# A change to a kernel

A Trainium2 kernel in Tile. Each change is traced through the code before it is run; then its result is given, and at the end why.

## The inputs

From the reference program:

~~~python
D_MODEL = 1024
BATCH = 1
SEQ = 512
DEPTH = 2
HEAD_DIM = 64
N_HEADS = D_MODEL // HEAD_DIM
SB_HEADS = N_HEADS // 2
NSA_HEADS = N_HEADS - SB_HEADS
NSA_KV_GROUPS = 2
FOX_HEADS = N_HEADS
CMP_LEN = 32
CMP_STRIDE = 16
SEL_LEN = 64
SEL_TOP = 16
WINDOW = 512
N_BRANCH = 3
Q_BLOCK = 128
ROPE_THETA = 500000.0
ROT_DIM = HEAD_DIM // 4
D_FF = 256 * ((8 * D_MODEL // 3 + 255) // 256)
CONV_WIDTH = 3
NORM_EPS = 1e-6
N_EVEN = (DEPTH + 1) // 2
N_ODD = DEPTH // 2
SB_W = SB_HEADS * HEAD_DIM
NSA_QW = NSA_HEADS * HEAD_DIM
NSA_KVW = NSA_KV_GROUPS * HEAD_DIM
EVEN_SPLITS = (SB_W, SB_W, SB_W, NSA_QW) + (NSA_KVW,) * 6 + (NSA_HEADS * N_BRANCH,)
EVEN_IN = sum(EVEN_SPLITS)
FOX_W = FOX_HEADS * HEAD_DIM
ODD_SPLITS = (FOX_W, FOX_W, FOX_W, FOX_HEADS)
ODD_IN = sum(ODD_SPLITS)
kernel_name = 'hybrid_stickbreak_nsa_fox_convffn'
_drawn_inputs = setup_inputs
def setup_inputs(seed: int = 0) -> dict:
    key = jax.random.key(seed)
    k = jax.random.split(key, 17)
    def nrm(kk, shape, scale):
        return jax.random.normal(kk, shape, jnp.float32) * scale
    d = D_MODEL
    lc = CMP_LEN * HEAD_DIM
    return {
        'x': nrm(k[0], (BATCH, SEQ, d), 1.0),
        'attn_norm': 1.0 + nrm(k[1], (DEPTH, d), 0.02),
        'ffn_norm': 1.0 + nrm(k[2], (DEPTH, d), 0.02),
        'ev_w_in': nrm(k[3], (N_EVEN, d, EVEN_IN), d ** -0.5),
        'ev_cmp_pos_k': nrm(k[4], (N_EVEN, CMP_LEN, HEAD_DIM), 0.2),
        'ev_cmp_pos_v': nrm(k[5], (N_EVEN, CMP_LEN, HEAD_DIM), 0.2),
        'ev_cmp_w_k': nrm(k[6], (N_EVEN, lc, HEAD_DIM), lc ** -0.5),
        'ev_cmp_w_v': nrm(k[7], (N_EVEN, lc, HEAD_DIM), lc ** -0.5),
        'ev_w_out': nrm(k[8], (N_EVEN, SB_W + NSA_QW, d), (SB_W + NSA_QW) ** -0.5),
        'od_w_in': nrm(k[9], (N_ODD, d, ODD_IN), d ** -0.5),
        'od_b_f': 2.0 + nrm(k[10], (N_ODD, FOX_HEADS), 0.5),
        'od_w_out': nrm(k[11], (N_ODD, FOX_W, d), FOX_W ** -0.5),
        'ffn_w_in': nrm(k[12], (DEPTH, d, 2 * D_FF), d ** -0.5),
        'ffn_conv_w': nrm(k[13], (DEPTH, CONV_WIDTH, D_FF), CONV_WIDTH ** -0.5),
        'ffn_conv_b': nrm(k[14], (DEPTH, D_FF), 0.02),
        'ffn_w_out': nrm(k[15], (DEPTH, D_FF, d), D_FF ** -0.5),
        'final_norm': 1.0 + nrm(k[16], (d,), 0.02),
    }
def setup_inputs(seed=0):
    import zlib
    import numpy as np
    out = dict(_drawn_inputs(seed))
    spreads = {}
    factors = {'attn_norm': 3.165,
     'ffn_norm': 2.782,
     'ev_cmp_pos_k': 8.0,
     'ffn_conv_b': 4.187,
     'final_norm': 2.864}
    for name, (base, spread) in spreads.items():
        noise = np.random.default_rng([zlib.crc32(name.encode()), seed]).standard_normal(out[name].shape)
        drawn = base * np.exp(spread * noise) if base else spread * noise
        out[name] = jnp.asarray(drawn.astype(out[name].dtype))
    for name, factor in factors.items():
        out[name] = (out[name] * factor).astype(out[name].dtype)
    return out
~~~

## The kernel

This version passes the check below. Parts that the changes do not touch are left out, as marked.

~~~python
from contextlib import ExitStack
import numpy as np
import concourse.bass as bass
import concourse.tile as tile
from concourse import mybir
from concourse._compat import with_exitstack
F32 = mybir.dt.float32
F32R = mybir.dt.float32r
BF = mybir.dt.bfloat16
AF = mybir.ActivationFunctionType
ALU = mybir.AluOpType
AX = mybir.AxisListType
PSUM = bass.MemoryType.PSUM
P = 128
SEQ = 512
D = 1024
NK = D // P
NF = 22
NB = SEQ // P
NEG = -1.0e30
EPS = 1e-6
POFF = ({0: 0, 1: 512, 3: 896, 2: 1024}, {2: 1280, 0: 1536, 1: 2048, 3: 2432})
TGRP = (((0, 0),), ((0, 1), (0, 3)), ((0, 2), (1, 2)), ((1, 0),), ((1, 1), (1, 3)))
EOFF = [0, 128, 384, 768]
NPERM = [0, 4, 1, 5, 2, 6, 3, 7]
CORD = [0, 1, 4, 2, 5, 3, 6, 7]
class Fill:
    def __init__(self):
        self.q = []
    def add(self, *gens):
        self.q.extend([g, False] for g in gens)
    def _start(self, n):
        for it in self.q[:n]:
            if not it[1]:
                it[1] = True
                next(it[0])
    def step(self, n):
        while n > 0 and self.q:
            self._start(2)
            try:
                if next(self.q[0][0]) == "wait":
                    return
                n -= 1
            except StopIteration:
                self.q.pop(0)
    def all(self):
        while self.q:
            self.step(1)
    def get(self, d, key):
        while key not in d:
            self.step(1)
        return d[key]
def pipeline(pairs, fill, steps):
    p1 = p2 = None
    for n, h in enumerate(list(pairs) + [None, None]):
        s = [lambda: (h.S((3,)), h.S((2,))), lambda: h.N(2), lambda: (h.S((0, 1)), h.N(0))] if h is not None else [None] * 3
        t = [lambda k=k: p1.T(k) for k in range(5)] if p1 is not None else [None] * 5
        v = p2.V if p2 is not None else None
        xs = h.extra.S if h is not None and h.extra is not None else None
        xt = p1.extra.T if p1 is not None and p1.extra is not None else None
        if h is not None and h.slow:
            seq = [s[0], t[0], "fill", t[1], "fill", s[2], v, "fill", t[2], "fill", t[3], "fill", t[4], "fill", xt]
        else:
            seq = [s[0], t[0], "fill", s[1], s[2], v, t[1], "fill", xs, t[2], "fill", t[3], "fill", t[4], "fill", xt]
        f, nf, done, m = steps(n), seq.count("fill"), 0, 0
        for a in seq:
            if a == "fill":
                m += 1
                want = f * m // nf
                fill.step(want - done)
                done = want
            elif a is not None:
                a()
        p2, p1 = p1, h
@with_exitstack
def trunk(ctx, tc, A):
    nc = tc.nc
    pe, act, dve, pool, sp = nc.tensor, nc.scalar, nc.vector, nc.gpsimd, nc.sync
    EP = ctx.enter_context
    cp = EP(tc.tile_pool(name="cp", bufs=1))
    xp = EP(tc.tile_pool(name="xp", bufs=1))
    wp = EP(tc.tile_pool(name="wp", bufs=2))
    pp = EP(tc.tile_pool(name="pp", bufs=2, space=PSUM))
    def mm(out, l, r, st, sp_):
        pe.matmul(out, l, r, start=st, stop=sp_)
    def s_banks():
        return pp.tile([P, 2, SEQ], F32, tag="s", bufs=2, name="s")
    def s_bank():
        return s_banks()[:, 0]
    def table(last=None):
        if last is None:
            return act.preload_act_table_set("natural_log_exp_and_others").ins
        with tc.issue_after(last):
            return act.preload_act_table_set("natural_log_exp_and_others").ins
    silu = []
    X, XX = [], []
    def load_x(first=False):
        X.clear()
        XX.clear()
        for c in range(0, NK, 2):
            t = xp.tile([P, 2, SEQ], F32, tag=f"x{c // 2}", name=f"x{c // 2}")
            XX.append(t)
            for h in range(2):
                (act if first and c + h in (0, 2) else sp).dma_start(t[:, h], A["x"][c + h])
                X.append(t[:, h])
    def spare(n, shape, name, dt=F32):
        return xp.tile(shape, dt, tag=f"x{n}", name=name)
    XH = [xp.tile([P, SEQ], F32R, name=f"xh{c}") for c in range(NK)]
    XL = [xp.tile([P, SEQ], F32R, name=f"xl{c}") for c in range(NK)]
    ng = cp.tile([P, 5, NK], F32, name="ng")
    rstd = cp.tile([P, SEQ], F32, name="rstd")
    rtok = cp.tile([P, NB], F32, name="rtok")
    ident = cp.tile([P, P], F32, name="ident")
    maskb = []
    mk = cp.tile([P, SEQ], F32, name="mk")
    ones = cp.tile([P, P], F32, name="ones")
    conv = cp.tile([P, 2, NF, 4], F32, name="conv")
    mask32 = wp.tile([P, 2, 2, P], F32, tag="sq", bufs=2, name="mask32")
    def load_consts(pool0):
        maskb.append(pool0.tile([P, 2, 2, P], BF, name="maskb"))
        for t, n in ((ones, "ones"), (ident, "ident"), (mask32, "mask2"), (mk, "mk"), (conv, "conv")):
            sp.dma_start(t, A[n])
        pool.tensor_copy(maskb[0], mask32)
    def warm():
        z = wp.tile([P, SEQ], BF, tag="sq", bufs=2, name="zero")
        pool.memset(z, 0.0)
        ps = pp.tile([P, SEQ], F32, tag="t", bufs=1, name="t")
        for n in range(12):
            mm(ps, z[:, 0:P], z, n == 0, n == 11)
    def weights(src, shape, alloc=None, pieces=1):
        w = wp.tile(shape, F32, tag="wraw", bufs=2, name="wraw")
        if pieces > 1:
            h = wp.tile(shape, F32R, tag="whi", bufs=2, name="whi")
            l = wp.tile(shape, F32R, tag="wlo", bufs=2, name="wlo")
            n = shape[1] // pieces
            for c in range(0, shape[1], n):
                sp.dma_start(w[:, c:c + n], src[:, c:c + n])
            return h, l, w
        sp.dma_start(w, src)
        if alloc is not None:
            h, l = alloc(shape)
        else:
            h = wp.tile(shape, F32R, tag="whi", bufs=2, name="whi")
            l = wp.tile(shape, F32R, tag="wlo", bufs=2, name="wlo")
        act.copy(h, w)
        dve.tensor_sub(l, w, h.bitcast(F32))
        return h, l
    def unit(src, use, ps=None, hl=None):
        h, l = weights(src, [P, NK, P]) if hl is None else hl
        yield
        ps = pp.tile([P, SEQ], F32, tag="mm", bufs=2, name="mm") if ps is None else ps()
        for k in range(NK):
            mm(ps, h[:, k], XH[k], k == 0, False)
            mm(ps, l[:, k], XH[k], False, False)
            mm(ps, h[:, k], XL[k], False, k == NK - 1)
            if k == NK - 1:
                use(ps)
            yield
    def vgroup(srcs, n, use, allocs=(None, None)):
        ws = [weights(s, [P, NK // 2, n], a) for s, a in zip(srcs, allocs)]
        yield
        for tb in range(NB):
            t = slice(tb * P, tb * P + P)
            ps = pp.tile([P, SEQ], F32, tag="mm", bufs=2, name="mm")
            for k in range(NK):
                h, l = ws[k // 4]
                o = ps[:, 0:n]
                mm(o, XH[k][:, t], h[:, k % 4], k == 0, False)
                mm(o, XH[k][:, t], l[:, k % 4], False, False)
                mm(o, XL[k][:, t], h[:, k % 4], False, k == NK - 1)
                if k == NK - 1:
                    use(tb, ps)
                if k % 2 == 1:
                    yield
    ACC = [None]
    def squares(c, eng=pool):
        sq = wp.tile([P, SEQ], F32, tag="sq", bufs=2, name="sq")
        act.activation(sq, X[c], AF.Square)
        if c == 0:
            ACC[0] = cp.tile([P, SEQ], F32, tag="acc", name="acc")
            eng.tensor_copy(ACC[0], sq)
        else:
            eng.tensor_add(ACC[0], ACC[0], sq)
    def feed(c, layer):
        scale_x(c, layer)
        squares(c)
    def scale_x(c, layer):
        g = ng[:, layer, c:c + 1]
        act.activation(XH[c], X[c], AF.Copy, scale=g)
        dve.scalar_tensor_tensor(XL[c], X[c], g, XH[c].bitcast(F32), op0=ALU.mult, op1=ALU.subtract)
    eps = cp.tile([P, 1], F32, name="eps")
    pool.memset(eps, EPS)
    def inv_sqrt(r, ss, n):
        t = wp.tile([P, SEQ], F32, tag="sq", bufs=2, name="rs_t")
        u = wp.tile([P, SEQ], F32, tag="sq", bufs=2, name="rs_u")
        t, u = t[:, :n], u[:, :n]
        dve.tensor_scalar(t, ss, 1.0 / D, EPS, op0=ALU.mult, op1=ALU.add)
        act.activation(u, ss, AF.Ln, bias=eps, scale=1.0 / D)
        act.activation(r, u, AF.Exp, scale=-0.5)
        dve.tensor_mul(u, r, r)
        dve.scalar_tensor_tensor(u, t, -0.5, u, op0=ALU.mult, op1=ALU.mult)
        dve.scalar_tensor_tensor(r, u, 1.5, r, op0=ALU.add, op1=ALU.mult)
    def finish(fp, src, oh, ol):
# ... lines 204 to 206 left out
        for m in ms:
            own = lambda sh: tuple(fp.tile(sh, F32R, tag=f"{t}{sh[1]}", bufs=1, name=t) for t in ("fh", "fl"))
# ... lines 209 to 212 left out
        st = s_banks()
        def products(m, b, ps, ks):
            for k in ks:
                h, l = hw[m][k]
                o, t = ps[:, 0:width[b]], parts[b]
                mm(o, h, oh[k][:, t], k == 0, False)
                mm(o, l, oh[k][:, t], False, False)
                mm(o, h, ol[k][:, t], False, k == n - 1)
        def square(m, b, ps):
            t, w = parts[b], width[b]
            added.append(dve.tensor_add(X[m][:, t], X[m][:, t], ps[:, 0:w]).ins)
            sq = fp.tile([P, SEQ], F32, tag="sq2", bufs=4, name="sq")
            act.activation(sq[:, 0:w], X[m][:, t], AF.Square)
            return sq[:, 0:w]
        def scale(b, cs):
            t = parts[b]
            for c in cs:
                if c in ms:
                    dve.scalar_tensor_tensor(X[c][:, t], X[c][:, t], ng[:, 4, c:c + 1], rstd[:, t], op0=ALU.mult, op1=ALU.mult)
                else:
                    dve.tensor_mul(X[c][:, t], X[c][:, t], rstd[:, t])
                if c % 2 == 1:
                    (act if c in (1, 5) else sp).dma_start(A["out"][c - 1:c + 1, :, t].rearrange("c p s -> p c s"), XX[c // 2][:, :, t])
        sqs = {}
        added = []
        for b in range(2):
            for m in ms:
                ps = pp.tile([P, SEQ], F32, tag="mm", bufs=2, name="mm")
# ... lines 241 to 260 left out
    def norm_stats(tok):
        st = s_banks()
        ps, ps2 = st[:, 0], st[:, 1]
        mm(ps, ones, ACC[0], True, True)
        inv_sqrt(rstd, ps, SEQ)
        if tok:
            for tb in range(NB):
                mm(ps2[:, tb:tb + 1], ACC[0][:, tb * P:tb * P + P], ones[:, 0:1], True, True)
            inv_sqrt(rtok, ps2[:, :NB], NB)
    def evac(qp, ps, scale, tag, bufs):
        f = qp.tile([P, SEQ], F32, tag=tag, bufs=bufs, name=tag)
        if scale == 1.0:
            dve.tensor_mul(f, ps, rstd)
        else:
            dve.scalar_tensor_tensor(f, ps, scale, rstd, op0=ALU.mult, op1=ALU.mult)
        return f
    def put_v(vt, h0, nh, tb, ps, c0):
        src = ps[:, c0:c0 + nh * 64].rearrange("p (h d) -> p h d", d=64)
        act.activation(vt[:, h0:h0 + nh, tb], src, AF.Copy, scale=rtok[:, tb:tb + 1])
    HALF = (slice(0, 64), slice(64, 128))
    class Pair:
        slow = False
        def __init__(self, ap, q, k, vt, vh, get_o, first, last, bias=None, gate=None, extra=None, done=None):
            self.__dict__.update(locals())
            self.started = False
        def start(self):
            if self.started:
                return
            self.started = True
            self.q, self.k = self.q(), self.k()
            if self.bias is not None:
                self.bias = self.bias()
            self.e = self.ap.tile([P, 2, 1280], F32, tag="e", bufs=2, name="e")
            self.nm = self.ap.tile([P, 2, NB], F32, tag="nm", bufs=2, name="nm")
            self.dn = self.ap.tile([P, 2, NB], F32, tag="dn", bufs=2, name="dn")
        def scores(self, ii, more):
            self.start()
            ps = s_banks()
            for i in ii:
                w = P * (i + 1)
                o = EOFF[i] - EOFF[ii[0]]
                t = slice(i * P, i * P + P)
                for hd, r in enumerate(HALF):
                    mm(ps[:, hd, o:o + w], self.q[r, t], self.k[r, 0:w], True, more is None)
                if more is not None:
                    for hd, r in enumerate(HALF):
                        more(ps[:, hd, o:o + w], r, i)
            return ps
# ... lines 309 to 320 left out
        def N(self, b):
            dn = self.dn[:, :, b:b + 2]
            dve.reciprocal(dn, dn)
            if self.gate is not None:
                dve.tensor_mul(dn, dn, self.gate[:, :, b:b + 2])
            for i in (b + 1, b):
                for hd in range(2):
                    ei = self.e[:, hd, EOFF[i]:EOFF[i] + P * (i + 1)]
                    pool.tensor_scalar(ei, ei, self.dn[:, hd, i:i + 1], 1.0, op0=ALU.mult, op1=ALU.mult)
        def T(self, n):
            if n == 0:
                self.ph = self.ap.tile([P, 2560], F32, tag="ph", bufs=2, name="ph")
            ps = pp.tile([P, SEQ], F32, tag="t", bufs=1, name="t")
            for hd, j in TGRP[n]:
                for i in range(j, NB):
                    o = POFF[hd][j] - 512 * n + (i - j) * P
                    pe.transpose(ps[:, o:o + P], self.e[:, hd, EOFF[i] + j * P:EOFF[i] + j * P + P], ident)
            act.copy(self.ph[:, 512 * n:512 * n + 512], ps)
        def V(self):
            vt, o = self.vt(), self.get_o()
            for j in (0, 1, 3, 2):
                w = SEQ - j * P
                for hd, r in enumerate(HALF):
                    p0 = POFF[hd][j]
                    mm(o[r, j * P:SEQ], vt[:, self.vh + hd, j], self.ph[:, p0:p0 + w],
                       self.first and j == 0, self.last and j == 2)
            if self.done is not None:
                self.done(o)
    class SbPair(Pair):
        slow = True
        def S(self, ii):
            def more(ps, r, i):
                for n in range(2):
                    mm(ps[:, i * P:i * P + P], maskb[0][r, 0, n], maskb[0][r, 1, n], False, n == 1)
# ... lines 355 to 358 left out
            lt = self.ap.tile([P, 2, SEQ], F32, tag="lt", bufs=2, name="lt")
# ... lines 360 to 371 left out
        def N(self, b):
            pass
    def out_pair(of, oh, ol):
        act.copy(oh, of)
        dve.tensor_sub(ol, of, oh.bitcast(F32))
    def proj(m, srcs, oh, ol, use=None, ready=None):
        n = len(oh)
        ws = [(weights(src, [P, kn, P]), kn) for src, kn in srcs]
        yield
        while ready is not None and not ready():
            yield "wait"
        ps = pp.tile([P, SEQ], F32, tag="mm", bufs=2, name="mm")
        k = 0
        for (h, l), kn in ws:
            for kk in range(kn):
                mm(ps, h[:, kk], oh[k], k == 0, False)
                mm(ps, l[:, kk], oh[k], False, False)
                mm(ps, h[:, kk], ol[k], False, k == n - 1)
                k += 1
                if k == n:
                    dve.tensor_add(X[m], X[m], ps)
                    if use is not None:
                        use(m)
                yield
    def layer0():
        with ExitStack() as es:
            qp = es.enter_context(tc.tile_pool(name="qp0", bufs=2))
            ap = es.enter_context(tc.tile_pool(name="ap0", bufs=2))
            c0 = es.enter_context(tc.tile_pool(name="c0", bufs=1))
            rc = c0.tile([P, SEQ], F32, tag="rc", name="rc")
            rs = c0.tile([P, SEQ], F32, tag="rs", name="rs")
            OH = [c0.tile([P, SEQ], F32R, name=f"oh{c}") for c in range(4)]
            OL = [c0.tile([P, SEQ], F32R, name=f"ol{c}") for c in range(4)]
            def o_tiles(c):
                c = CORD.index(c)
                if c >= 4 and c % 2 == 0:
                    t = ap.tile([P, 4, SEQ], F32R, tag="vtA" if c == 4 else "vtB", bufs=1, name=f"o{c}")
                    for d in range(2):
                        OH.append(t[:, d])
                        OL.append(t[:, 2 + d])
                return OH[c], OL[c]
            gates = c0.tile([P, NB, 24], F32, name="gates")
            gate = c0.tile([P, 3, 8, NB], F32, name="gate")
            Q, K, VT = {}, {}, {}
            def rope(f):
                s = ap.tile([P, SEQ], F32, tag="swp", bufs=1, name="swp")
                pool.memset(s, 0.0)
                for b in (0, 64):
                    sp.dma_start(s[b:b + 8], f[b + 8:b + 16])
                    sp.dma_start(s[b + 8:b + 16], f[b:b + 8])
                dve.tensor_mul(f, f, rc)
                dve.tensor_mul(s, s, rs)
                dve.tensor_add(f, f, s)
            def q_use(key, rp):
                def use(ps):
                    f = evac(qp, ps, 0.125, "q", 3)
                    if rp:
                        rope(f)
                    Q[key] = f
                return use
            def k_use(key, rp, tag="k"):
                def use(ps):
                    f = evac(qp, ps, 1.0, tag, 2 if tag == "k" else 1)
                    if rp:
                        rope(f)
                    K[key] = f
                return use
            def v_use(key):
                def use(tb, ps):
                    if tb == 0:
                        tag = "vn" if key == "n" else "vt" + "AB"[key]
                        VT["new"] = ap.tile([P, 4, NB, 64], F32, tag=tag, bufs=1, name="vt")
                    put_v(VT["new"], 0, 4, tb, ps, 0)
                    if key == "n":
                        act.activation(gates[:, tb], ps[:, 256:280], AF.Exp, scale=nrt[:, tb:tb + 1])
                    if tb == NB - 1:
                        VT[key] = VT["new"]
                        if key == "n":
                            make_gates()
                return use
            U = A["wu0"]
            v_own = (lambda sh: (ap.tile(sh, F32R, tag="vhi", bufs=1, name="vhi"), ap.tile(sh, F32R, tag="vlo", bufs=1, name="vlo")), None)
            v_sp = [lambda sh, n=n: (spare(2 * n, sh, "vhi", F32R), spare(2 * n + 1, sh, "vlo", F32R)) for n in range(2)]
            def wv(g):
                a = A[f"wv0_{g}"]
                return [a[0], a[1]]
            OF = {}
            def new_o():
                o = pp.tile([P, SEQ], F32, tag="o", bufs=1, name="o")
                return o
            def pair_done(c):
                def done(o):
                    out_pair(o, *o_tiles(c))
                    OF[c] = True
                return done
            nrt = c0.tile([P, NB], F32, name="nrt")
            cm = c0.tile([P, NB, 32], F32, name="cm")
            cv = c0.tile([P, NB], F32, name="cv")
            fl = Fill()
            h, l, w = weights(U[0], [P, NK, P], pieces=4)
            act.dma_start(ng, A["ng"])
            load_x(True)
            table()
            warm()
# ... lines 476 to 482 left out
            def early_bank():
                if not early:
                    early.append(s_banks())
                early.append(True)
                return early[0][:, len(early) - 2]
            fl.add(unit(U[0], q_use(0, False), hl=(h, l)), unit(U[4], k_use(0, False)),
                   unit(U[1], q_use(1, False), early_bank), unit(U[5], k_use(1, False), early_bank),
                   vgroup(wv(0), 256, v_use(0), v_sp))
            fl._start(2)
            load_consts(c0)
            for c in range(NK):
                squares(c, dve)
            fl.step(NK - 1)
            fl._start(3)
            norm_stats(True)
            dve.tensor_scalar(nrt, rtok, -1.0, None, op0=ALU.mult)
            sp.dma_start(rc, A["ropec"])
            sp.dma_start(rs, A["ropes"])
            sp.dma_start(cm, A["cmask"])
            sp.dma_start(cv, A["cvalid"])
            fl.all()
            T2 = {}
            def c_use(key):
                def use(ps):
                    f = evac(qp, ps, 1.0, "k", 2)
                    t2 = spare(0 if key == "k" else 3, [P, 2, SEQ], "t2")
                    for g in range(2):
                        sp.dma_start(t2[0:64, g], f[g * 64:g * 64 + 64])
                        sp.dma_start(t2[64:128, g, 0:SEQ - 1], f[g * 64:g * 64 + 64, 1:SEQ])
                    pt = c0.tile([P, 16], F32, name="pos" + key)
                    sp.dma_start(pt, A["pos" + key])
                    wc = spare(1, [P, 16, 64], "wc")
                    sp.dma_start(wc, A["wc" + key])
                    gt = spare(2, [P, 16, 2, 31], "gt")
                    for g in range(2):
                        for half in range(2):
                            v = t2[:, g, half * 16:half * 16 + 496]
                            v = v.rearrange("p (c r two) -> p r c two", r=8, two=2)[:, :, :, 0]
                            b = pt[:, half * 8:half * 8 + 8].unsqueeze(2).to_broadcast([P, 8, 31])
                            dve.tensor_add(gt[:, half * 8:half * 8 + 8, g], v, b)
                    T2[key] = (gt, wc)
                return use
            def compress(key):
                yield
                gt, wc = T2[key]
                ps2 = pp.tile([P, SEQ], F32, tag="mm", bufs=2, name="mm")
                for lp in range(16):
                    gg = gt[:, lp].rearrange("p g c -> p (g c)")
                    if key == "k":
                        mm(ps2[0:64, 0:62], wc[:, lp], gg, lp == 0, lp == 15)
                    else:
                        mm(ps2[0:62, 0:64], gg, wc[:, lp], lp == 0, lp == 15)
                if key == "k":
                    kc = c0.tile([64, 2, 31], F32, name="kc")
                    dve.tensor_copy(kc.rearrange("p g c -> p (g c)"), ps2[0:64, 0:62])
                    ks = c0.tile([64, 62], F32, name="ks")
                    pool.memset(ks, 0.0)
                    kcf = kc.rearrange("p g c -> p (g c)")
                    sp.dma_start(ks[0:8], kcf[8:16])
                    sp.dma_start(ks[8:16], kcf[0:8])
                    tab = c0.tile([64, 2, 62], F32, name="ctab")
                    sp.dma_start(tab, A["ctab"])
                    dve.tensor_mul(kcf, kcf, tab[:, 0])
                    dve.tensor_mul(ks, ks, tab[:, 1])
                    dve.tensor_add(kcf, kcf, ks)
                    bd = c0.tile([P, 2, 32], F32, name="bd")
                    pool.memset(bd, 0.0)
                    for g in range(2):
                        sp.dma_start(bd[g * 64:g * 64 + 64, g, 0:31], kc[:, g])
                    T2["bd"] = bd
                else:
                    vc = c0.tile([64, 2, 64], F32R, name="vc")
                    act.copy(vc[0:62, 0], ps2[0:62, 0:64])
                    dve.tensor_sub(vc[0:62, 1], ps2[0:62, 0:64], vc[0:62, 0].bitcast(F32))
                    vz = c0.tile([P, 2, P], F32R, name="vz")
                    pool.memset(vz.bitcast(F32), 0.0)
                    for g in range(2):
                        c = slice(64 * g, 64 * g + 64)
                        for r, b in ((g * 32, 0), (64 + g * 32, 0), (g * 32, 1)):
                            sp.dma_start(vz[r:r + 31, b, c].bitcast(F32), vc[g * 31:g * 31 + 31, b].bitcast(F32))
                    T2["vz"] = vz
                yield
            def make_gates():
                g = gates.rearrange("p t c -> p (t c)")
                dve.tensor_scalar(g, g, 1.0, None, op0=ALU.add)
                dve.reciprocal(g, g)
                dve.tensor_copy(gate.rearrange("p b h t -> p t h b"),
                                gates.rearrange("p t (h b) -> p t h b", b=3))
            class Cmp:
                def __init__(self, p):
                    self.p = p
                def S(self):
                    p = self.p
                    qf = fl.get(Q, ("n", p))
                    ps = s_bank()
                    bd = fl.get(T2, "bd").rearrange("p h c -> p (h c)")
                    for i in range(NB):
                        mm(ps[:, i * 64:i * 64 + 64], qf[:, i * P:i * P + P], bd, True, True)
                    s = ap.tile([P, NB, 2, 32], F32, tag="cs", bufs=1, name="cs")
                    m = ap.tile([P, NB, 2], F32, tag="cmx", bufs=1, name="cmx")
                    z = ps[:, 0:256].rearrange("p (t h c) -> p t h c", h=2, c=32)
                    dve.tensor_tensor(s, z, cm.unsqueeze(2).to_broadcast([P, NB, 2, 32]), op=ALU.add)
                    dve.tensor_reduce(m, s, axis=AX.X, op=ALU.max)
                    dve.tensor_tensor(s, s, m.unsqueeze(3).to_broadcast([P, NB, 2, 32]), op=ALU.subtract)
                    act.activation(s, s, AF.Exp)
                    dve.tensor_reduce(m, s, axis=AX.X, op=ALU.add)
                    dve.reciprocal(m, m)
                    dve.tensor_mul(m, m, cv.unsqueeze(2).to_broadcast([P, NB, 2]))
                    dve.tensor_mul(m, m, gate[:, 0, 2 * p:2 * p + 2].rearrange("p h t -> p t h"))
                    dve.tensor_tensor(s, s, m.unsqueeze(3).to_broadcast([P, NB, 2, 32]), op=ALU.mult)
                    self.s = s
                def T(self):
                    pt = pp.tile([P, SEQ], F32, tag="t", bufs=1, name="t")
                    for i in range(NB):
                        pe.transpose(pt[0:64, i * P:i * P + P], self.s[:, i].rearrange("p h c -> p (h c)"), ident)
                    pc = ap.tile([P, SEQ], F32R, tag="pc", bufs=1, name="pc")
                    act.copy(pc[0:64], pt[0:64])
                    dve.tensor_sub(pc[64:128], pt[0:64], pc[0:64].bitcast(F32))
                    self.pc = pc
            def nsa_pairs(p):
                box = []
                cmp = Cmp(p)
                def first_o():
                    o = new_o()
                    vz = fl.get(T2, "vz")
                    for b in range(2):
                        mm(o, vz[:, b], cmp.pc, b == 0, False)
                    box.append(o)
                    return o
                for b, key in ((1, "s"), (2, "w")):
                    yield Pair(ap, lambda: fl.get(Q, ("n", p)), lambda key=key: fl.get(K, key), lambda: fl.get(VT, "n"),
                               2 * (b - 1), first_o if b == 1 else (lambda: box[0]), False, b == 2,
                               gate=gate[:, b, 2 * p:2 * p + 2], extra=cmp if b == 1 else None,
                               done=pair_done(4 + p) if b == 2 else None)
            qk = lambda p: (unit(U[p], q_use(p, False)), unit(U[4 + p], k_use(p, False)))
            nq = lambda p: unit(U[8 + p], q_use(("n", p), True))
            sb = [SbPair(ap, lambda p=p: fl.get(Q, p), lambda p=p: fl.get(K, p), lambda p=p: fl.get(VT, p // 2),
                         2 * (p % 2), new_o, True, True, done=pair_done(p)) for p in range(4)]
            nsa = [nsa_pairs(p) for p in range(4)]
            pairs = [sb[0], sb[1], *nsa[0], sb[2], *nsa[1], sb[3], *nsa[2], *nsa[3]]
            part = lambda m: proj(m, [(A["wo0"][m][:, 0:4], 4)], OH[:4], OL[:4], ready=lambda: all(c in OF for c in CORD[:4]))
            def mid():
                load_x()
                yield
                yield
            fl.add(unit(U[12], c_use("k")), nq(0), unit(U[14], k_use("s", True, "ks")), unit(U[13], c_use("v")),
                   compress("k"), vgroup(wv(2), 280, v_use("n"), v_own), compress("v"),
                   unit(U[15], k_use("w", True, "kw")), *qk(2), nq(1), mid(), vgroup(wv(1), 256, v_use(1), v_own),
                   *qk(3), nq(2), part(0), nq(3), *[part(m) for m in range(1, NK)])
            pipeline(pairs, fl, lambda n: (30, 30, 10, 10, 10, 12, 14, 8, 6, 8, 6, 6, 7, 7)[n])
            fl.all()
            fl.add(*[proj(m, [(A["wo0"][m][:, 4:8], 4)], OH[4:], OL[4:], lambda m: feed(m, 1)) for m in range(NK)])
            fl.all()
    layer0()
    def ffn(layer, nl, final):
        with ExitStack() as es:
            fp = es.enter_context(tc.tile_pool(name=f"fp{layer}", bufs=2))
            fl = Fill()
            for half in range(2):
                GH, GL = [], []
                def pair(c):
                    cw = conv[:, layer, c]
                    box = []
                    def use_a(ps):
                        a = fp.tile([P, SEQ], F32, tag="a", bufs=2, name="a")
                        t = fp.tile([P, SEQ], F32, tag="tt", bufs=2, name="tt")
                        box.append(t)
                        dve.tensor_mul(a, ps, rstd)
                        act.activation(t, a, AF.Identity, bias=cw[:, 3:4], scale=cw[:, 2:3])
                        dve.scalar_tensor_tensor(t[:, 2:], a[:, :SEQ - 2], cw[:, 0:1], t[:, 2:], op0=ALU.mult, op1=ALU.add)
                        dve.scalar_tensor_tensor(t[:, 1:], a[:, :SEQ - 1], cw[:, 1:2], t[:, 1:], op0=ALU.mult, op1=ALU.add)
                        silu.append(act.activation(t, t, AF.Silu).ins)
                    def use_b(ps):
                        b = fp.tile([P, SEQ], F32, tag="b", bufs=2, name="b")
                        dve.tensor_mul(b, ps, rstd)
                        dve.tensor_mul(b, b, box[0])
                        gh = fp.tile([P, SEQ], F32R, tag="gh", bufs=14, name="gh")
                        gl = fp.tile([P, SEQ], F32R, tag="gl", bufs=14, name="gl")
# ... lines 661 to 667 left out
                if not half:
                    fl.step(NK - 1)
                    norm_stats(False)
                fl.all()
                if half:
                    table(silu[-1])
                src = lambda m: [(A["wfo6"][layer, m, half], 6), (A["wfo5"][layer, m, half], 5)]
                use = (final if final else lambda m: feed(m, nl)) if half else None
                if half and final:
                    fl.add(*[proj(m, src(m), GH, GL, use) for m in range(NK - 2)])
                    fl.all()
                    finish(fp, src, GH, GL)
                    return
                fl.add(*[proj(m, src(m), GH, GL, use) for m in range(NK)])
                fl.all()
    ffn(0, 2, None)
    def layer1():
        with ExitStack() as es:
            qp = es.enter_context(tc.tile_pool(name="qp1", bufs=2))
            ap = es.enter_context(tc.tile_pool(name="ap1", bufs=2))
            c1 = es.enter_context(tc.tile_pool(name="c1", bufs=1))
            OH = [c1.tile([P, SEQ], F32R, name=f"oh{c}") for c in range(NK - 1)]
            OL = [c1.tile([P, SEQ], F32R, name=f"ol{c}") for c in range(NK - 1)]
            def o_tiles(c):
                if c == NK - 1:
                    OH.append(c1.tile([P, SEQ], F32R, tag="lf", name="oh7"))
                    OL.append(c1.tile([P, SEQ], F32R, tag="uo", name="ol7"))
                return OH[c], OL[c]
            bf = c1.tile([P, 16], F32, name="bf")
            sp.dma_start(bf, A["bf"])
            dp = es.enter_context(tc.tile_pool(name="dp", bufs=1, space=bass.MemoryType.DRAM))
            cd = dp.tile([16, SEQ], F32, name="cd")
            lf = c1.tile([P, NB, 16], F32, tag="lf", name="lf")
            uo = c1.tile([P, SEQ], F32, tag="uo", name="uo")
            sp.dma_start(uo, A["uo"])
            Q, K, VT = {}, {}, {}
            U = A["wu1"]
            def q_use(key):
                def use(ps):
                    Q[key] = evac(qp, ps, 0.125, "q", 3)
                return use
            def k_use(key):
                def use(ps):
                    K[key] = evac(qp, ps, 1.0, "k", 3)
                return use
            def v_use(g):
                def use(tb, ps):
                    if tb == 0:
                        VT["new"] = ap.tile([P, 4, NB, 64], F32, tag="vt", bufs=2, name="vt")
                    vt = VT["new"]
                    if tb == NB - 1:
                        VT[g] = vt
                    if g == 0:
                        y = c1.tile([P, 16], F32, name="fy")
                        ab = c1.tile([P, 16], F32, name="fab")
                        dve.scalar_tensor_tensor(y, ps[:, 256:272], rtok[:, tb:tb + 1], bf, op0=ALU.mult, op1=ALU.add)
                        act.activation(ab, y, AF.Abs)
                        act.activation(ab, ab, AF.Exp, scale=-1.0)
                        act.activation(ab, ab, AF.Ln, bias=1.0)
                        dve.tensor_scalar(y, y, 0.0, None, op0=ALU.min)
                        dve.tensor_sub(lf[:, tb], y, ab)
                    put_v(vt, 0, 4, tb, ps, 0)
                return use
            def wv(g):
                a = A[f"wv1_{g}"]
                return [a[0], a[1]]
            def cums():
                ps = s_bank()
                for tb in range(NB):
                    mm(ps[0:16, tb * P:SEQ], lf[:, tb], uo[:, 0:SEQ - tb * P], tb == 0, tb == NB - 1)
                cs = wp.tile([16, SEQ], F32, tag="sq", bufs=2, name="csum")
                act.activation(cs, ps[0:16], AF.Copy, scale=-1.0)
                sp.dma_start(cd, cs)
            CB = {}
            def gates(p):
                cb = ap.tile([P, 2, 1280], F32, tag="cb", bufs=2, name="cb")
                for i in reversed(range(NB)):
                    w = P * (i + 1)
                    sp.dma_start(cb[:, :, EOFF[i]:EOFF[i] + w],
                                 cd[2 * p:2 * p + 2, 0:w].unsqueeze(0).to_broadcast([P, 2, w]))
                    d = cb[:, :, EOFF[i] + w - P:EOFF[i] + w]
                    pool.tensor_tensor(d, d, mk[:, 384:512].unsqueeze(1).to_broadcast([P, 2, P]), op=ALU.add)
                CB[p] = cb
            fl = Fill()
            v_l1 = lambda sh: tuple(ap.tile([P, NK // 2, 272], F32R, tag=t, bufs=1, name=t)[:, :, 0:sh[2]] for t in ("vhi", "vlo"))
# ... lines 753 to 761 left out
            OF = {}
            def new_o():
                o = pp.tile([P, SEQ], F32, tag="o", bufs=1, name="o")
                return o
            def pair_done(c):
                def done(o):
                    out_pair(o, *o_tiles(c))
                    OF[c] = True
                return done
# ... lines 771 to 777 left out
            def bias(p):
                if p < 7:
                    gates(p + 1)
                return CB.pop(p)
# ... lines 782 to 786 left out
    def last(m):
        squares(m)
        act.activation(X[m], X[m], AF.Copy, scale=ng[:, 4, m:m + 1])
    ffn(1, 4, last)
def _units(w):
    k, n = w.shape
    return np.ascontiguousarray(w.reshape(k // P, P, n // P, P).transpose(2, 1, 0, 3))
def _vg(w):
    n = w.shape[1]
    return np.ascontiguousarray(w.reshape(2, 4, P, n).transpose(0, 2, 1, 3))
def _consts():
    f = np.float32
    inv = (f(500000.0) ** (-(np.arange(8, dtype=f) * f(2.0) / f(16)))).astype(f)
    def rope(pos):
        ang = (pos.astype(f)[:, None] * inv[None, :]).astype(f)
        c, s = np.cos(ang).astype(f), np.sin(ang).astype(f)
        C = np.ones((64, len(pos)), f)
        S = np.zeros((64, len(pos)), f)
        C[0:8], C[8:16] = c.T, c.T
        S[0:8], S[8:16] = -s.T, s.T
        return C, S
    C, S = rope(np.arange(SEQ))
# ... lines 809 to 816 left out
    return dict(
# ... lines 818 to 822 left out
        ropec=np.concatenate([C, C], 0), ropes=np.concatenate([S, S], 0),
        ctab=np.ascontiguousarray(np.stack([np.concatenate([c2, c2], 1), np.concatenate([s2, s2], 1)], 1)),
        cmask=cmask, cvalid=(tok >= 31).astype(f),
    )
def layout(inp):
    i = {k: np.asarray(v) for k, v in inp.items()}
    a = _consts()
    a["x"] = i["x"][0].T.reshape(NK, P, SEQ)
    norms = [i["attn_norm"][0], i["ffn_norm"][0], i["attn_norm"][1], i["ffn_norm"][1], i["final_norm"]]
    a["ng"] = np.stack(norms).reshape(5, NK, P).transpose(2, 0, 1)
    w = i["ev_w_in"][0]
    o = np.cumsum([0, 512, 512, 512, 512] + [128] * 6 + [24])
    sq, sk, sv, nq, kc, vc, ksl, vsl, kwn, vwn, g = [w[:, o[n]:o[n + 1]] for n in range(11)]
    nq = nq.reshape(D, 8, 64)[:, NPERM].reshape(D, 512)
    g = g.reshape(D, 8, 3)[:, NPERM].reshape(D, 24)
    a["wu0"] = _units(np.concatenate([sq, sk, nq, kc, vc, ksl, kwn], 1))
    for n, v in enumerate((sv[:, :256], sv[:, 256:], np.concatenate([vsl, vwn, g], 1))):
        a[f"wv0_{n}"] = _vg(v)
    wo = i["ev_w_out"][0].reshape(16, 64, D)
    wo = wo[list(range(8)) + [8 + h for h in NPERM]].reshape(NK, P, D)
    a["wo0"] = _units(wo[CORD].reshape(D, D))
    for n, key in (("k", "ev_cmp_pos_k"), ("v", "ev_cmp_pos_v")):
        a["pos" + n] = i[key][0].reshape(16, P).T
        a["wc" + n] = i["ev_cmp_w_" + n][0].reshape(16, P, 64).transpose(1, 0, 2)
    w = i["od_w_in"][0]
    a["wu1"] = _units(w[:, :2048])
    v = w[:, 2048:3072]
    a["wv1_0"] = _vg(np.concatenate([v[:, :256], w[:, 3072:3088]], 1))
    for g in range(1, 4):
        a[f"wv1_{g}"] = _vg(v[:, g * 256:g * 256 + 256])
    a["bf"] = np.broadcast_to(i["od_b_f"][0][None, :], (P, 16))
    a["wo1"] = _units(i["od_w_out"][0])
    fi = i["ffn_w_in"].reshape(2, NK, P, 2, NF, P)
    a["wfi"] = fi.transpose(0, 4, 3, 2, 1, 5).reshape(2, 2 * NF, P, NK, P)
    fo = i["ffn_w_out"].reshape(2, 2, 11, P, NK, P).transpose(0, 4, 1, 3, 2, 5)
    a["wfo6"], a["wfo5"] = fo[:, :, :, :, :6], fo[:, :, :, :, 6:]
    cw = np.concatenate([i["ffn_conv_w"], i["ffn_conv_b"][:, None]], 1)
    a["conv"] = cw.reshape(2, 4, NF, P).transpose(3, 0, 2, 1)
    return {k: np.ascontiguousarray(v) for k, v in a.items()}
def kernel(**inputs):
# ... lines 863 to 866 left out
    A = {n: nc.dram_tensor(n, a.shape, mybir.dt.from_np(a.dtype), kind="ExternalInput").ap() for n, a in arrays.items()}
    A["out"] = nc.dram_tensor("out", (NK, P, SEQ), F32, kind="ExternalOutput").ap()
# ... lines 869 to 873 left out
~~~

## The check

Each version is built for the chip and then run in the instruction-level simulator with its race detector on. The run must end, and the outputs must be finite and agree with the reference within bounds. A version can fail by a data race, a semaphore race, a deadlock, NaN or inf, wrong values, a read of memory that it has not written, or a refusal by the build. The simulator fills memory that was never written with NaN and refuses most reads of bytes that still belong to an earlier tile. Tile gives a tile its slot at its first write; tiles of one tag take their slots in the order in which the code first writes them, while other ready work may be reordered; a deadlock over slots is found when the kernel is built.

## Change 1, to the kernel above

~~~diff
--- before.py
+++ after.py
@@ -23,7 +23,6 @@
 TGRP = (((0, 0),), ((0, 1), (0, 3)), ((0, 2), (1, 2)), ((1, 0),), ((1, 1), (1, 3)))
 EOFF = [0, 128, 384, 768]
 NPERM = [0, 4, 1, 5, 2, 6, 3, 7]
-CORD = [0, 1, 4, 2, 5, 3, 6, 7]
 class Fill:
     def __init__(self):
         self.q = []
@@ -128,10 +127,10 @@
         for n in range(12):
             mm(ps, z[:, 0:P], z, n == 0, n == 11)
     def weights(src, shape, alloc=None, pieces=1):
+        wide = lambda pool, dt, tag, bufs: pool.tile([P, shape[1], -(-shape[2] // 32) * 32], dt, tag=tag, bufs=bufs, name=tag)[:, :, 0:shape[2]]
         w = wp.tile(shape, F32, tag="wraw", bufs=2, name="wraw")
         if pieces > 1:
-            h = wp.tile(shape, F32R, tag="whi", bufs=2, name="whi")
-            l = wp.tile(shape, F32R, tag="wlo", bufs=2, name="wlo")
+            h, l = wide(wp, F32R, "whi", 2), wide(wp, F32R, "wlo", 2)
             n = shape[1] // pieces
             for c in range(0, shape[1], n):
                 sp.dma_start(w[:, c:c + n], src[:, c:c + n])
@@ -140,8 +139,7 @@
         if alloc is not None:
             h, l = alloc(shape)
         else:
-            h = wp.tile(shape, F32R, tag="whi", bufs=2, name="whi")
-            l = wp.tile(shape, F32R, tag="wlo", bufs=2, name="wlo")
+            h, l = wide(wp, F32R, "whi", 2), wide(wp, F32R, "wlo", 2)
         act.copy(h, w)
         dve.tensor_sub(l, w, h.bitcast(F32))
         return h, l
@@ -278,6 +276,7 @@
         src = ps[:, c0:c0 + nh * 64].rearrange("p (h d) -> p h d", d=64)
         act.activation(vt[:, h0:h0 + nh, tb], src, AF.Copy, scale=rtok[:, tb:tb + 1])
     HALF = (slice(0, 64), slice(64, 128))
+    SM = [None]
     class Pair:
         slow = False
         def __init__(self, ap, q, k, vt, vh, get_o, first, last, bias=None, gate=None, extra=None, done=None):
@@ -291,8 +290,8 @@
             if self.bias is not None:
                 self.bias = self.bias()
             self.e = self.ap.tile([P, 2, 1280], F32, tag="e", bufs=2, name="e")
-            self.nm = self.ap.tile([P, 2, NB], F32, tag="nm", bufs=2, name="nm")
-            self.dn = self.ap.tile([P, 2, NB], F32, tag="dn", bufs=2, name="dn")
+            self.nm = SM[0].tile([P, 2, NB], F32, tag="nm", bufs=2, name="nm")
+            self.dn = SM[0].tile([P, 2, NB], F32, tag="dn", bufs=2, name="dn")
         def scores(self, ii, more):
             self.start()
             ps = s_banks()
@@ -396,22 +395,22 @@
     def layer0():
         with ExitStack() as es:
             qp = es.enter_context(tc.tile_pool(name="qp0", bufs=2))
+            c0 = es.enter_context(tc.tile_pool(name="c0", bufs=1))
             ap = es.enter_context(tc.tile_pool(name="ap0", bufs=2))
-            c0 = es.enter_context(tc.tile_pool(name="c0", bufs=1))
+            sm = SM[0] = es.enter_context(tc.tile_pool(name="sm0", bufs=1))
             rc = c0.tile([P, SEQ], F32, tag="rc", name="rc")
             rs = c0.tile([P, SEQ], F32, tag="rs", name="rs")
             OH = [c0.tile([P, SEQ], F32R, name=f"oh{c}") for c in range(4)]
             OL = [c0.tile([P, SEQ], F32R, name=f"ol{c}") for c in range(4)]
             def o_tiles(c):
-                c = CORD.index(c)
                 if c >= 4 and c % 2 == 0:
                     t = ap.tile([P, 4, SEQ], F32R, tag="vtA" if c == 4 else "vtB", bufs=1, name=f"o{c}")
                     for d in range(2):
                         OH.append(t[:, d])
                         OL.append(t[:, 2 + d])
                 return OH[c], OL[c]
-            gates = c0.tile([P, NB, 24], F32, name="gates")
-            gate = c0.tile([P, 3, 8, NB], F32, name="gate")
+            gates = sm.tile([P, NB, 24], F32, name="gates")
+            gate = sm.tile([P, 3, 8, NB], F32, name="gate")
             Q, K, VT = {}, {}, {}
             def rope(f):
                 s = ap.tile([P, SEQ], F32, tag="swp", bufs=1, name="swp")
@@ -464,9 +463,9 @@
                     out_pair(o, *o_tiles(c))
                     OF[c] = True
                 return done
-            nrt = c0.tile([P, NB], F32, name="nrt")
-            cm = c0.tile([P, NB, 32], F32, name="cm")
-            cv = c0.tile([P, NB], F32, name="cv")
+            nrt = sm.tile([P, NB], F32, name="nrt")
+            cm = sm.tile([P, NB, 32], F32, name="cm")
+            cv = sm.tile([P, NB], F32, name="cv")
             fl = Fill()
             h, l, w = weights(U[0], [P, NK, P], pieces=4)
             act.dma_start(ng, A["ng"])
@@ -509,7 +508,7 @@
                     for g in range(2):
                         sp.dma_start(t2[0:64, g], f[g * 64:g * 64 + 64])
                         sp.dma_start(t2[64:128, g, 0:SEQ - 1], f[g * 64:g * 64 + 64, 1:SEQ])
-                    pt = c0.tile([P, 16], F32, name="pos" + key)
+                    pt = sm.tile([P, 16], F32, name="pos" + key)
                     sp.dma_start(pt, A["pos" + key])
                     wc = spare(1, [P, 16, 64], "wc")
                     sp.dma_start(wc, A["wc" + key])
@@ -533,28 +532,28 @@
                     else:
                         mm(ps2[0:62, 0:64], gg, wc[:, lp], lp == 0, lp == 15)
                 if key == "k":
-                    kc = c0.tile([64, 2, 31], F32, name="kc")
+                    kc = sm.tile([64, 2, 31], F32, name="kc")
                     dve.tensor_copy(kc.rearrange("p g c -> p (g c)"), ps2[0:64, 0:62])
-                    ks = c0.tile([64, 62], F32, name="ks")
+                    ks = sm.tile([64, 62], F32, name="ks")
                     pool.memset(ks, 0.0)
                     kcf = kc.rearrange("p g c -> p (g c)")
                     sp.dma_start(ks[0:8], kcf[8:16])
                     sp.dma_start(ks[8:16], kcf[0:8])
-                    tab = c0.tile([64, 2, 62], F32, name="ctab")
+                    tab = sm.tile([64, 2, 62], F32, name="ctab")
                     sp.dma_start(tab, A["ctab"])
                     dve.tensor_mul(kcf, kcf, tab[:, 0])
                     dve.tensor_mul(ks, ks, tab[:, 1])
                     dve.tensor_add(kcf, kcf, ks)
-                    bd = c0.tile([P, 2, 32], F32, name="bd")
+                    bd = sm.tile([P, 2, 32], F32, name="bd")
                     pool.memset(bd, 0.0)
                     for g in range(2):
                         sp.dma_start(bd[g * 64:g * 64 + 64, g, 0:31], kc[:, g])
                     T2["bd"] = bd
                 else:
-                    vc = c0.tile([64, 2, 64], F32R, name="vc")
+                    vc = sm.tile([64, 2, 64], F32R, name="vc")
                     act.copy(vc[0:62, 0], ps2[0:62, 0:64])
                     dve.tensor_sub(vc[0:62, 1], ps2[0:62, 0:64], vc[0:62, 0].bitcast(F32))
-                    vz = c0.tile([P, 2, P], F32R, name="vz")
+                    vz = sm.tile([P, 2, P], F32R, name="vz")
                     pool.memset(vz.bitcast(F32), 0.0)
                     for g in range(2):
                         c = slice(64 * g, 64 * g + 64)
@@ -578,8 +577,8 @@
                     bd = fl.get(T2, "bd").rearrange("p h c -> p (h c)")
                     for i in range(NB):
                         mm(ps[:, i * 64:i * 64 + 64], qf[:, i * P:i * P + P], bd, True, True)
-                    s = ap.tile([P, NB, 2, 32], F32, tag="cs", bufs=1, name="cs")
-                    m = ap.tile([P, NB, 2], F32, tag="cmx", bufs=1, name="cmx")
+                    s = sm.tile([P, NB, 2, 32], F32, tag="cs", bufs=1, name="cs")
+                    m = sm.tile([P, NB, 2], F32, tag="cmx", bufs=1, name="cmx")
                     z = ps[:, 0:256].rearrange("p (t h c) -> p t h c", h=2, c=32)
                     dve.tensor_tensor(s, z, cm.unsqueeze(2).to_broadcast([P, NB, 2, 32]), op=ALU.add)
                     dve.tensor_reduce(m, s, axis=AX.X, op=ALU.max)
@@ -619,17 +618,17 @@
             sb = [SbPair(ap, lambda p=p: fl.get(Q, p), lambda p=p: fl.get(K, p), lambda p=p: fl.get(VT, p // 2),
                          2 * (p % 2), new_o, True, True, done=pair_done(p)) for p in range(4)]
             nsa = [nsa_pairs(p) for p in range(4)]
-            pairs = [sb[0], sb[1], *nsa[0], sb[2], *nsa[1], sb[3], *nsa[2], *nsa[3]]
-            part = lambda m: proj(m, [(A["wo0"][m][:, 0:4], 4)], OH[:4], OL[:4], ready=lambda: all(c in OF for c in CORD[:4]))
+            pairs = sb + [h for n in nsa for h in n]
+            part = lambda m: proj(m, [(A["wo0"][m][:, 0:4], 4)], OH[:4], OL[:4], ready=lambda: 3 in OF)
             def mid():
                 load_x()
                 yield
                 yield
-            fl.add(unit(U[12], c_use("k")), nq(0), unit(U[14], k_use("s", True, "ks")), unit(U[13], c_use("v")),
-                   compress("k"), vgroup(wv(2), 280, v_use("n"), v_own), compress("v"),
-                   unit(U[15], k_use("w", True, "kw")), *qk(2), nq(1), mid(), vgroup(wv(1), 256, v_use(1), v_own),
-                   *qk(3), nq(2), part(0), nq(3), *[part(m) for m in range(1, NK)])
-            pipeline(pairs, fl, lambda n: (30, 30, 10, 10, 10, 12, 14, 8, 6, 8, 6, 6, 7, 7)[n])
+            fl.add(*qk(2), vgroup(wv(1), 256, v_use(1), v_own), *qk(3), unit(U[12], c_use("k")), nq(0),
+                   unit(U[14], k_use("s", True, "ks")), compress("k"), vgroup(wv(2), 280, v_use("n"), v_own),
+                   unit(U[13], c_use("v")), unit(U[15], k_use("w", True, "kw")), compress("v"),
+                   nq(1), mid(), part(0), part(1), nq(2), part(2), part(3), nq(3), *[part(m) for m in range(4, NK)])
+            pipeline(pairs, fl, lambda n: (20, 25, 25, 25, 10, 8, 8, 8, 8, 8, 8, 8, 8, 8)[n])
             fl.all()
             fl.add(*[proj(m, [(A["wo0"][m][:, 4:8], 4)], OH[4:], OL[4:], lambda m: feed(m, 1)) for m in range(NK)])
             fl.all()
@@ -686,6 +685,7 @@
             qp = es.enter_context(tc.tile_pool(name="qp1", bufs=2))
             ap = es.enter_context(tc.tile_pool(name="ap1", bufs=2))
             c1 = es.enter_context(tc.tile_pool(name="c1", bufs=1))
+            sm = SM[0] = es.enter_context(tc.tile_pool(name="sm1", bufs=1))
             OH = [c1.tile([P, SEQ], F32R, name=f"oh{c}") for c in range(NK - 1)]
             OL = [c1.tile([P, SEQ], F32R, name=f"ol{c}") for c in range(NK - 1)]
             def o_tiles(c):
@@ -693,7 +693,7 @@
                     OH.append(c1.tile([P, SEQ], F32R, tag="lf", name="oh7"))
                     OL.append(c1.tile([P, SEQ], F32R, tag="uo", name="ol7"))
                 return OH[c], OL[c]
-            bf = c1.tile([P, 16], F32, name="bf")
+            bf = sm.tile([P, 16], F32, name="bf")
             sp.dma_start(bf, A["bf"])
             dp = es.enter_context(tc.tile_pool(name="dp", bufs=1, space=bass.MemoryType.DRAM))
             cd = dp.tile([16, SEQ], F32, name="cd")
@@ -718,8 +718,8 @@
                     if tb == NB - 1:
                         VT[g] = vt
                     if g == 0:
-                        y = c1.tile([P, 16], F32, name="fy")
-                        ab = c1.tile([P, 16], F32, name="fab")
+                        y = sm.tile([P, 16], F32, name="fy")
+                        ab = sm.tile([P, 16], F32, name="fab")
                         dve.scalar_tensor_tensor(y, ps[:, 256:272], rtok[:, tb:tb + 1], bf, op0=ALU.mult, op1=ALU.add)
                         act.activation(ab, y, AF.Abs)
                         act.activation(ab, ab, AF.Exp, scale=-1.0)
@@ -839,8 +839,7 @@
     for n, v in enumerate((sv[:, :256], sv[:, 256:], np.concatenate([vsl, vwn, g], 1))):
         a[f"wv0_{n}"] = _vg(v)
     wo = i["ev_w_out"][0].reshape(16, 64, D)
-    wo = wo[list(range(8)) + [8 + h for h in NPERM]].reshape(NK, P, D)
-    a["wo0"] = _units(wo[CORD].reshape(D, D))
+    a["wo0"] = _units(wo[list(range(8)) + [8 + h for h in NPERM]].reshape(D, D))
     for n, key in (("k", "ev_cmp_pos_k"), ("v", "ev_cmp_pos_v")):
         a["pos" + n] = i[key][0].reshape(16, P).T
         a["wc" + n] = i["ev_cmp_w_" + n][0].reshape(16, P, 64).transpose(1, 0, 2)
~~~

### Trace

1. Hunks in order.
- `CORD` is removed; `o_tiles` indexes by `c`; the host `wo0` loses the `CORD` permutation.
- `weights`: "whi"/"wlo" are allocated with the last dim rounded up to 32.
- `nm`, `dn` and the small tiles (`gates`, `gate`, `nrt`, `cm`, `cv`, `pt`, `kc`, `ks`, `tab`, `bd`, `vc`, `vz`, `cs`, `cmx`, `bf`, `fy`, `fab`) move to new pools `sm0`/`sm1`; `c0` opens before `ap0`.
- `pairs` becomes sb0..sb3, then s0, w0, .. s3, w3; `part` is ready on `3 in OF`.
- The fill order and step budgets change. Tags touched: "q" (3), "k" (2), "vtA", "vtB", "vn", "vhi"/"vlo", x0..x3, "wraw"/"whi"/"wlo" (2), PSUM "mm" (2), "o" (1), "t" (1).

2. `wide`. Default callers pass last dims 128, 256, 272 or 280. 128 and 256 are unchanged; 280 becomes 288, so the slot is 4·288·4 = 4608 bytes against 4480. `h` and `l` are written and read through the same `[:, :, 0:shape[2]]` view, so the pad is never read. Growth is 128 bytes a slot.

3. Output chunk order. `pair_done(p)` runs for sb0..3 (c = 0..3), then w0..w3 (c = 4..7). c = 4 appends OH[4], OH[5]; c = 6 appends OH[6], OH[7]. Host rows are heads 0..7, then 8+NPERM, so chunk c holds the pair written at c. `wo0[m][:, 0:4]` meets OH[:4], the sb outputs, finished in order 0..3, so `3 in OF` implies all four. o4 takes "vtA" at n = 7, after sb1.V (n = 3); o6 takes "vtB" after sb3.V (n = 5). Consistent.

4. `SM[0]` is set at the head of `layer0` and `layer1`, before any `Pair.start`. The layer 1 pair construction is left out. Moved tiles keep their writers.

5. Step costs. `_start` consumes the first yield of queue entries 0 and 1 (the weight load). After that a unit costs 8 steps, a vgroup 16, `compress` 1, `mid` 1, `part` 4. A `use` runs inside the last step; the pop happens on the next call. Cumulative ends: q2 8, k2 16, vg1 32, q3 40, k3 48, ck 56, nq0 64, ks 72, compress k 73, vgn 89, cv 97, kw 105, compress v 106, nq1 114, mid 115, part0 119, part1 123, nq2 131, part2 135, part3 139, nq3 147, part4..7 163.

6. Pipeline by hand, five fills a trip.
- n=0: 0→20. n=1: →45, sb0.T. Q2 (8) is the third "q" slot. K2 (16) reuses K0's slot; sb0 scores are issued in n=0 without fill dependence on it. Q3 (40) reuses Q0; K3 (48) reuses K1, whose scores are issued by then.
- n=2: sb2 starts, →70; sb0.V needs VT[0], present. ck (56) takes K2's slot: sb2's last `S((0, 1))` comes after two fills (55), so it precedes. nq0 (64) takes Q1's slot.
- n=3: sb3, →95. VT[1] was finished at 32. vgn ends at 89 with `make_gates`.
- n=4: s0 needs Q("n",0) at 64 and K["s"] at 72, both present. First fill →97, cv (K3's slot; sb3 scores done in n=3). `N(2)` reads `gate`, written at 89. `cmp0.S` needs `bd` (73). Ends at 105, kw done. sb2.V runs.
- n=5: w0 finds K["w"]. Budget 8 splits 1,2,1,2,2. First fill: 106, compress v gives `vz`. sb3.V sets OF[3]. →113. `cmp0.T` at the end.
- n=6: s1 start calls `fl.get(Q, ("n", 1))`, one step →114.

7. Does `load_x` in `mid` run before compress v has read its spares? `load_x()` precedes the first yield, so it runs when `mid` becomes entry 1. At step 106 the queue is [compress v, nq1, mid]: kw is popped, `_start(2)` starts nq1, and compress v runs its matmuls on `gt` (x2) and `wc` (x1). On step 107 compress v is popped and `mid` starts. The new x tiles therefore wait only on readers already issued. No cycle.

8. Spare tags for key "v". cv's `t2` takes x3 (earlier `vlo` of the first vgroup, long read), `wc` x1 and `gt` x2, whose key "k" readers ran at 73, before 97. The order is now ck, compress k, cv, compress v. `t2[64:128, g, 511]` is unwritten; the largest index read is 16 + 30·16 + 14 = 510.

9. "vhi"/"vlo" with bufs=1. vg1 now has 256 columns first, vgn 280 second; the tag is sized to the larger. vgn's load starts at step 73 at the latest, vg1's matmuls ended at 32. The second half uses "whi". Queue entry 0 as vgroup holds one "whi" slot and entry 1 the other: two live. When a vgroup is entry 1, the running unit holds one and the vgroup takes the other; the next entry starts only after the pop. vgn as entry 1 beside compress k needs one. Never three live.

10. "vtB" for VT[1] is first used by vg1, "vn" by vgn, each with no earlier holder. `VT["new"]` is set by one vgroup at a time.

11. Can a "wait" spin for ever? `fl.get` loops `step(1)`; if part0 were at the head before OF[3], an `fl.get` of a key behind it would hang the trace. part0 reaches the head after step 115, in n=6; OF[3] was set in n=5. part0 is started (weights only) earlier, and `ready` is tested only at the head. Closed. `X[m]` in `proj` is read after `mid` refilled `X`; `OH[:4]` has four entries from the start.

12. Later trips. n=6: 114→122; s0.V calls `first_o` with `vz` and `cmp0.pc` present. n=7: →130, w0.V. n=8: s2 gets nq2, →131, then →139. nq2 takes Q3's slot? "q" order is Q0, Q1, Q2, Q3, nq0, nq1, nq2, nq3: nq1 follows Q2, nq2 follows Q3, nq3 follows nq0, all past their last score. n=9: →147, nq3 done for s3 at n=10. n=10, 11: →163. All parts end before the second `proj` round, which adds into X[m] after them.

13. "o" bufs=1 and `Cmp` tiles. V order is sb3 (n=5), s0 (6), w0 (7), s1 (8); s_p opens `o`, w_p closes it with `out_pair` before s_{p+1} allocates. Per p, `cmp.S` is at n=4+2p, `cmp.T` at 5+2p, the read of `pc` at 6+2p. `cs` is read at 5+2p before the next write at 6+2p; the next `pc` write is at 7+2p. One slot suffices for each.

14. Space. The same tiles exist in other pools; at most 512 bytes a partition are added by `wide`, and only if a 272- or 280-wide load sets the slot. The total cannot be formed from the printed lines. Pool order changes addresses; the float32r operands stay element-aligned, as the Trainium skill's "SBUF — State Buffer" requires a start at a multiple of the element size.

15. Weighing. No fault follows from the printed lines. The riskiest new access is `load_x` in `mid` taking x1/x2 near compress v; `nq(1)` standing between `compress("v")` and `mid()` delays the load until those matmuls are issued. The residual risk is SBUF space at build. The forecast is a pass.

Verdict before the run: it passes the check (chance of passing: 80 in 100).

### Result

The version passed the check.

## Why change 1 passed

A near version read memory that it had not written, or went out of bounds:

~~~text
RuntimeError: Attempt to read data for sbuf tensor gate_116 (id: 42) accessed memory that's uninitialized
~~~

From that version to this one:

~~~diff
--- before.py
+++ after.py
@@ -626,8 +626,8 @@
                 yield
             fl.add(*qk(2), vgroup(wv(1), 256, v_use(1), v_own), *qk(3), unit(U[12], c_use("k")), nq(0),
-                   unit(U[14], k_use("s", True, "ks")), compress("k"), unit(U[13], c_use("v")),
-                   unit(U[15], k_use("w", True, "kw")), compress("v"), vgroup(wv(2), 280, v_use("n"), v_own),
+                   unit(U[14], k_use("s", True, "ks")), compress("k"), vgroup(wv(2), 280, v_use("n"), v_own),
+                   unit(U[13], c_use("v")), unit(U[15], k_use("w", True, "kw")), compress("v"),
                    nq(1), mid(), part(0), part(1), nq(2), part(2), part(3), nq(3), *[part(m) for m in range(4, NK)])
-            pipeline(pairs, fl, lambda n: (20, 20, 20, 20, 12, 10, 8, 8, 8, 8, 8, 8, 8, 8)[n])
+            pipeline(pairs, fl, lambda n: (20, 25, 25, 25, 10, 8, 8, 8, 8, 8, 8, 8, 8, 8)[n])
             fl.all()
             fl.add(*[proj(m, [(A["wo0"][m][:, 4:8], 4)], OH[4:], OL[4:], lambda m: feed(m, 1)) for m in range(NK)])
~~~

The weakest place is `gate`. Q, K, VT, `bd` and `vz` are fetched through `fl.get`, which steps the fill until the writer is issued. `gate` is handed over as a bare slice, `gate=gate[:, b, 2 * p:2 * p + 2]`. So only the fill order and the budgets place `make_gates()` ahead of `dve.tensor_mul(dn, dn, self.gate[:, :, b:b + 2])`. This rule comes from the code; the message confirms the refusal of an unwritten read.

Here `vgroup(wv(2), 280, v_use("n"), v_own)` follows `compress("k")` (step 73) and ends at step 89. The budgets `20, 25, 25, 25` reach 95, and the first fill of trip 4 reaches 97 before `N(2)` of the first NSA pair. The margin is 8 steps.

In the near version that vgroup stood behind cv (81), kw (89) and `compress("v")` (90), so it ended at 106. The budgets `20, 20, 20, 20` reach 80, and the first fill adds 12·1//5 = 2. `N(2)` was issued at 82, with `gate` unwritten: "gate_116 ... uninitialized". The message names no reader; `N(2)` is the likely one.

By count, both lines are needed (not run): the new order alone gives 82 < 89, and the new budgets alone give 97 < 106. The original kernel wrote `gate` at 49, with `30, 30` reaching 60 first.

On a chip. No chip run of this version is shown, and a pass in the simulator leaves that open.

The trace in hindsight. Step 6 decided it: "`N(2)` reads `gate`, written at 89", at fill 97. Step 15 ranked `load_x` in `mid` as the riskiest access; the near run points to `gate`, which no `fl.get` guards.

Step 6 has two false counts. "five fills a trip" holds only for the non-slow sequence; `SbPair` trips 0 to 3 have six. "after two fills (55)" is therefore 45 + 25·2//6 = 53. That is still before ck at 56, and the trip totals do not change.

Step 4 and the 272 width in step 2 rested on left-out layer 1 lines; step 14 formed no total. The pass settles SBUF space at build and the slot orders.

To carry over. When a change reorders a fill queue or its step budgets, list the tiles that consumers read without `fl.get` (here `gate`). Count the step of each writer against the step reached at its first read, using the fill count of each sequence.
